# A change to a kernel

A Trainium2 kernel in Tile for eight cores. Each change is traced through the code before it is run; then its result is given, and at the end why.

## The inputs

From the reference program:

~~~python
D_MODEL = 1024
BATCH = 1
SEQ = 256
DEPTH = 2
HEAD_DIM = 64
N_GROUP_HEADS = D_MODEL // (4 * HEAD_DIM)
N_SB_HEADS = N_GROUP_HEADS
N_GLA_HEADS = N_GROUP_HEADS
N_DIL_HEADS = N_GROUP_HEADS
N_FOX_HEADS = N_GROUP_HEADS
N_MIX_HEADS = N_SB_HEADS + N_GLA_HEADS + N_DIL_HEADS + N_FOX_HEADS
GLA_KEY_DIM = HEAD_DIM // 2
GLA_GATE_RANK = 16
GLA_GATE_TAU = 16.0
GLA_CHUNK = 16
DIL_PAIRS = ((128, 1), (512, 4), (2048, 16))
DIL_BLOCK = 128
Q_BLOCK = 128
PEER_HEADS = 8
PEER_N_KEYS = 128
PEER_N_EXPERTS = PEER_N_KEYS * PEER_N_KEYS
PEER_QUERY_DIM = 256
PEER_TOPK = 16
PEER_TOKEN_BLOCK = 128
NORM_EPS = 1e-6
GROUP_W = N_GROUP_HEADS * HEAD_DIM
GLA_QK_W = N_GLA_HEADS * GLA_KEY_DIM
IN_SPLITS = (GROUP_W, GROUP_W, GROUP_W,
             GLA_QK_W, GLA_QK_W, GROUP_W, GROUP_W, GLA_GATE_RANK,
             GROUP_W, GROUP_W, GROUP_W,
             GROUP_W, GROUP_W, GROUP_W, N_FOX_HEADS)
PROJ_W = sum(IN_SPLITS)
_drawn_inputs = setup_float32
def setup_float32(seed: int = 0) -> dict:
    key = jax.random.key(0)
    ks = jax.random.split(key, 14)
    f32 = jnp.float32
    x = jax.random.normal(ks[0], (BATCH, SEQ, D_MODEL), f32)
    norm_mix_g = 1.0 + 0.02 * jax.random.normal(ks[1], (DEPTH, D_MODEL), f32)
    w_in = jax.random.normal(ks[2], (DEPTH, D_MODEL, PROJ_W), f32) * D_MODEL ** -0.5
    w_gla_up = jax.random.normal(ks[3], (DEPTH, GLA_GATE_RANK, GLA_QK_W), f32) * GLA_GATE_RANK ** -0.5
    b_gla = 0.1 * jax.random.normal(ks[4], (DEPTH, GLA_QK_W), f32)
    b_fox = 3.0 + 0.1 * jax.random.normal(ks[5], (DEPTH, N_FOX_HEADS), f32)
    head_norm_g = 1.0 + 0.02 * jax.random.normal(ks[6], (DEPTH, N_MIX_HEADS, HEAD_DIM), f32)
    w_out = jax.random.normal(ks[7], (DEPTH, N_MIX_HEADS * HEAD_DIM, D_MODEL), f32) * (N_MIX_HEADS * HEAD_DIM) ** -0.5
    norm_ffn_g = 1.0 + 0.02 * jax.random.normal(ks[8], (DEPTH, D_MODEL), f32)
    w_peer_q = jax.random.normal(ks[9], (DEPTH, D_MODEL, PEER_HEADS * PEER_QUERY_DIM), f32) * D_MODEL ** -0.5
    peer_sub_keys = jax.random.normal(ks[10], (DEPTH, PEER_HEADS, 2, PEER_N_KEYS, PEER_QUERY_DIM // 2), f32) * (PEER_QUERY_DIM // 2) ** -0.5
    peer_u = jax.random.normal(ks[11], (DEPTH, PEER_N_EXPERTS, D_MODEL), f32) * D_MODEL ** -0.5
    peer_v = 0.25 * jax.random.normal(ks[12], (DEPTH, PEER_N_EXPERTS, D_MODEL), f32)
    norm_final_g = 1.0 + 0.02 * jax.random.normal(ks[13], (D_MODEL,), f32)
    return {'x': x, 'norm_mix_g': norm_mix_g, 'w_in': w_in, 'w_gla_up': w_gla_up, 'b_gla': b_gla,
            'b_fox': b_fox, 'head_norm_g': head_norm_g, 'w_out': w_out, 'norm_ffn_g': norm_ffn_g,
            'w_peer_q': w_peer_q, 'peer_sub_keys': peer_sub_keys, 'peer_u': peer_u, 'peer_v': peer_v,
            'norm_final_g': norm_final_g}
def setup_float32(seed=0):
    import zlib
    import numpy as np
    out = dict(_drawn_inputs(seed))
    spreads = {}
    factors = {'b_gla': 3.005, 'norm_ffn_g': 2.881, 'norm_final_g': 2.754}
    for name, (base, spread) in spreads.items():
        noise = np.random.default_rng([zlib.crc32(name.encode()), seed]).standard_normal(out[name].shape)
        drawn = base * np.exp(spread * noise) if base else spread * noise
        out[name] = jnp.asarray(drawn.astype(out[name].dtype))
    for name, factor in factors.items():
        out[name] = (out[name] * factor).astype(out[name].dtype)
    return out
def setup_inputs():
    return {k: jnp.asarray(v).astype(jnp.bfloat16) for k, v in setup_float32(0).items()}
~~~

## The kernel

This version passes the check below. Parts that the changes do not touch are left out, as marked.

~~~python
from contextlib import ExitStack
import concourse.bass as bass
from concourse import mybir
from concourse.kernels.custom_comms import mesh
AX = ("core_a", "core_b", "hbm")
F16 = mybir.dt.float16
BF = mybir.dt.bfloat16
F32 = mybir.dt.float32
U32 = mybir.dt.uint32
I32 = mybir.dt.int32
A = mybir.AluOpType
ACT = mybir.ActivationFunctionType
XX = mybir.AxisListType.X
GROUPS = [list(range(8))]
NEG = -1.0e30
EPS = 1e-6
def input_shard_spec():
    return {
        "w_gla_up": (None, None, ("core_a", "core_b")),
        "b_gla": (None, ("core_a", "core_b")),
        "b_fox": (None, ("core_a", "core_b")),
        "w_peer_q": (None, None, AX),
        "peer_sub_keys": (None, AX, None, None, None),
        "peer_u": (None, AX, None),
        "peer_v": (None, AX, None),
    }
K1, K2, Q1, Q2, VV, RR, GQ, GK, FF, NC_ = 0, 128, 208, 336, 400, 656, 720, 848, 976, 1104
def kernel(tc, ins, outs):
    nc = tc.nc
    V, S, G, T = nc.vector, nc.scalar, nc.gpsimd, nc.tensor
    pid = nc.partition_id()
    hd = nc.snap(pid // 2, min_val=0, max_val=3) if hasattr(nc, "snap") else pid // 2
    qb = nc.snap(pid % 2, min_val=0, max_val=1) if hasattr(nc, "snap") else pid % 2
    with ExitStack() as st:
        cst = st.enter_context(tc.sbuf_pool(name="cst", bufs=1))
        sb = st.enter_context(tc.sbuf_pool(name="sb", bufs=1))
        ps = st.enter_context(tc.psum_pool(name="ps", bufs=6))
# ... lines 38 to 40 left out
        TABLE = "natural_log_exp_and_others"
        def bank(dt=F32, n=512):
            return ps.tile([128, n], dt, tag="b", name="b")
        xin = sb.tile([128, 2, 1024], BF, tag="fr", name="xin")
        nc.sync.dma_start(out=xin[:], in_=ins["x"][0].rearrange("(a p) d -> p a d", p=128))
        def load_win(l):
            w = sb.tile([128, 8, NC_], BF, tag="win", name="win")
            src = ins["w_in"][l].rearrange("(a p) c -> p a c", p=128)
            def ld(dst, col, width, stride):
                nc.sync.dma_start(out=w[:, :, dst:dst + width], in_=src[:, :, bass.ds(hd * stride + col, width)])
            ld(K1, 256, 64, 64)
            ld(K1 + 64, 1808, 64, 64)
            ld(K2, 2576, 64, 64)
            nc.sync.dma_start(out=w[:, :, K2 + 64:K2 + 80], in_=src[:, :, 1536:1552])
            ld(Q1, 0, 64, 64)
            ld(Q1 + 64, 1552, 64, 64)
            ld(Q2, 2320, 64, 64)
            ld(VV, 512, 64, 64)
            ld(VV + 64, 1024, 64, 64)
            ld(VV + 128, 2064, 64, 64)
            ld(VV + 192, 2832, 64, 64)
            ld(RR, 1280, 64, 64)
            ld(GQ, 768, 32, 32)
            ld(GK, 896, 32, 32)
            ld(FF, 3088, 1, 1)
            for r in range(1, 4):
                G.tensor_copy(out=w[:, :, GQ + 32 * r:GQ + 32 * r + 32], in_=w[:, :, GQ:GQ + 32])
                G.tensor_copy(out=w[:, :, GK + 32 * r:GK + 32 * r + 32], in_=w[:, :, GK:GK + 32])
            G.tensor_copy(out=w[:, :, FF + 1:FF + 128], in_=w[:, :, FF:FF + 1].to_broadcast([128, 8, 127]))
            return w
        gl = cst.tile([40, 128], BF, name="gl")
        nc.scalar.dma_start(out=gl[0:16, :], in_=ins["norm_mix_g"][:, :].flatten().rearrange("(a p) -> a p", p=128))
        nc.scalar.dma_start(out=gl[16:32, :], in_=ins["norm_ffn_g"][:, :].flatten().rearrange("(a p) -> a p", p=128))
        nc.scalar.dma_start(out=gl[32:40, :], in_=ins["norm_final_g"][:].rearrange("(a p) -> a p", p=128))
        wup = cst.tile([128, 2, 32], BF, name="wup")
        nc.scalar.dma_start(out=wup[64:80], in_=ins["w_gla_up"][:, :, :].rearrange("l r k -> r l k"))
        brow = cst.tile([128, 2, 33], BF, name="brow")
        nc.scalar.dma_start(out=brow[64:65, :, 0:32], in_=ins["b_gla"][:, :].unsqueeze(0))
        nc.scalar.dma_start(out=brow[64:65, :, 32:33], in_=ins["b_fox"][:, :].unsqueeze(0))
        hgr = cst.tile([128, 2, 4, 64], BF, name="hgr")
        for l in range(2):
            nc.scalar.dma_start(
                out=hgr[:, l],
                in_=ins["head_norm_g"][l].rearrange("(y h) c -> h y c", y=4)[bass.ds(hd, 1)].to_broadcast([128, 4, 64]),
            )
        win = [load_win(0), None]
        def load_wo(l):
            w = sb.tile([128, 4, 2, 1024], BF, tag="win", name="wo")
            src = ins["w_out"][l].rearrange("(a b h c) n -> b c h a n", a=2, b=2, h=4, c=64)
            for b in range(2):
                for a in range(2):
                    nc.sync.dma_start(out=w[64 * b:64 * b + 64, :, a, :], in_=src[b][:, :, a, :])
            return w
        def load_wq(l):
            w = sb.tile([128, 8, 256], BF, tag="wq", name="wq")
            nc.sync.dma_start(out=w[:], in_=ins["w_peer_q"][l].rearrange("(a p) c -> p a c", p=128))
            k = sb.tile([128, 2, 128], BF, tag="ky", name="ky")
            nc.sync.dma_start(out=k[:], in_=ins["peer_sub_keys"][l, 0].rearrange("c n d -> n c d"))
            return w, k
        wq, ky = load_wq(0)
        un = {}
        uTs = {}
        d0 = cst.tile([128, 128], F32, name="d0")
        G.iota(d0[:], pattern=[[-1, 128]], base=0, channel_multiplier=1, allow_small_or_imprecise_dtypes=True)
        idb = cst.tile([128, 128], BF, name="idb")
        V.tensor_scalar(out=idb[:], in0=d0[:], scalar1=0.0, scalar2=None, op0=A.is_equal)
        idh = cst.tile([128, 128], F16, name="idh")
        V.tensor_scalar(out=idh[:], in0=d0[:], scalar1=0.0, scalar2=None, op0=A.is_equal)
        onb = cst.tile([128, 256], BF, name="onb")
        V.memset(onb[:], 1.0)
        iof = cst.tile([128, 128], F16, name="iof")
        G.iota(iof[:], pattern=[[1, 128]], base=0, channel_multiplier=0, allow_small_or_imprecise_dtypes=True)
        ep1 = cst.tile([128, 1], F32, name="ep1")
        V.memset(ep1[:], 1024.0 * EPS)
        ep2 = cst.tile([128, 1], F32, name="ep2")
        V.memset(ep2[:], EPS)
        io16 = cst.tile([128, 16], F16, name="io16")
        V.tensor_copy(out=io16[:], in_=iof[:, 0:16])
        blk = cst.tile([128, 128], F16, name="blk")
        bl = sb.tile([128, 128], F32, tag="co", name="bl")
        bl2 = sb.tile([128, 128], F32, tag="eq", name="bl2")
        G.iota(bl[:], pattern=[[-16, 8], [0, 16]], base=0, channel_multiplier=1, allow_small_or_imprecise_dtypes=True)
        V.tensor_scalar(out=bl2[:], in0=bl[:], scalar1=0.0, scalar2=None, op0=A.is_ge)
        V.scalar_tensor_tensor(out=blk[:], in0=bl[:], scalar=15.0, in1=bl2[:], op0=A.is_le, op1=A.mult)
        S.preload_act_table_set(TABLE)
        pg = bank(BF, 1024)
        T.transpose(pg[:, 0:40], gl[:], idb[0:40, 0:40])
        g32 = cst.tile([128, 40], F32, name="g32")
        V.tensor_scalar(out=g32[:], in0=pg[:, 0:40], scalar1=32.0, scalar2=None, op0=A.mult)
        xT = sb.tile([128, 8, 256], F32, tag="xT", bufs=2, name="xT")
        for a in range(2):
            pt = bank(BF, 1024)
            for d in range(8):
                T.transpose(pt[:, 128 * d:128 * d + 128], xin[:, a, 128 * d:128 * d + 128], idb[:])
            (V.tensor_copy if a else S.copy)(
                out=xT[:, :, 128 * a:128 * a + 128], in_=pt[:].rearrange("p (d t) -> p d t", d=8))
        dl2 = sb.tile([128, 2, 256], F32, tag="gab", name="dl2")
        G.iota(dl2[:], pattern=[[128, 2], [-1, 256]], base=0, channel_multiplier=1, allow_small_or_imprecise_dtypes=True)
        dl = sb.tile([128, 256], F32, tag="zs", name="dl")
        V.tensor_copy(out=dl[:], in_=dl2[:, bass.ds(qb, 1), :].rearrange("p a s -> p (a s)"))
        mS = cst.tile([128, 256], F32, name="mS")
        V.tensor_scalar(out=mS[:], in0=dl[:], scalar1=0.0, scalar2=NEG, op0=A.is_le, op1=A.mult)
        mF = cst.tile([128, 256], F32, name="mF")
        V.tensor_scalar(out=mF[:], in0=dl[:], scalar1=0.0, scalar2=NEG, op0=A.is_lt, op1=A.mult)
        dp = sb.tile([128, 256], F32, tag="zF", name="dp")
        V.tensor_scalar(out=dp[:], in0=dl[:], scalar1=0.0, scalar2=None, op0=A.max)
        c1 = sb.tile([128, 256], F32, tag="zD", name="c1")
        V.tensor_scalar(out=c1[:], in0=dp[:], scalar1=128.0, scalar2=None, op0=A.is_le)
        di = sb.tile([128, 256], I32, tag="cum", name="di")
        V.tensor_copy(out=di[:], in_=dp[:])
        for r in (3, 15):
            c2 = sb.tile([128, 256], F32, tag="sa", name="c2")
            di2 = sb.tile([128, 256], I32, tag="cs", name="di2")
            V.tensor_scalar(out=di2[:], in0=di[:], scalar1=r, scalar2=None, op0=A.bitwise_and)
            V.tensor_scalar(out=c2[:], in0=di2[:], scalar1=0.0, scalar2=None, op0=A.is_equal)
            V.tensor_tensor(out=c1[:], in0=c1[:], in1=c2[:], op=A.add)
        cz = sb.tile([128, 256], F32, tag="bF", name="cz")
        V.tensor_scalar(out=cz[:], in0=c1[:], scalar1=0.0, scalar2=NEG, op0=A.is_equal, op1=A.mult)
        V.tensor_scalar(out=c1[:], in0=c1[:], scalar1=1.0, scalar2=None, op0=A.max)
        mD = cst.tile([128, 256], F32, name="mD")
        S.activation(out=mD[:], in_=c1[:], func=ACT.Ln)
        V.tensor_tensor(out=cz[:], in0=cz[:], in1=mF[:], op=A.add)
        V.tensor_tensor(out=mD[:], in0=mD[:], in1=cz[:], op=A.add)
        sl4 = cst.tile([128, 4], F32, name="sl4")
        for h in range(4):
            V.memset(sl4[:, h:h + 1], -(2.0 ** (-2.0 * (h + 1))))
        slp = cst.tile([128, 1], F32, name="slp")
        V.tensor_copy(out=slp[:], in_=sl4[:, bass.ds(hd, 1)])
        V.scalar_tensor_tensor(out=mD[:], in0=dp[:], scalar=slp[:], in1=mD[:], op0=A.mult, op1=A.add)
        ks2 = sb.tile([128, 2, 2, 128], F32, tag="gmn", name="ks2")
        G.iota(ks2[:], pattern=[[128, 2], [-128, 2], [1, 128]], base=0, channel_multiplier=-1,
               allow_small_or_imprecise_dtypes=True)
        mG = cst.tile([128, 2, 128], F32, name="mG")
        V.tensor_scalar(out=mG[:], in0=ks2[:, bass.ds(qb, 1)].rearrange("p a b t -> p (a b) t"), scalar1=0.0,
                        scalar2=None, op0=A.is_ge)
        mq = cst.tile([128, 2, 4, 16], F32, name="mq")
        V.memset(mq[:], 0.0)
        for g in range(4):
            V.memset(mq[32 * g:32 * g + 32, :, g, :], 32.0 ** -0.5)
        ones = cst.tile([128, 512], F32, name="ones")
        V.memset(ones[:], 1.0)
        rst = cst.tile([128, 2, 256], F32, name="rst")
        V.memset(rst[:], 1.0)
        V.memset(rst[:, 1, 0:1], 0.0)
        wup4 = cst.tile([128, 2, 4, 32], BF, name="wup4")
        br4 = cst.tile([128, 2, 2, 128], BF, name="br4")
        for l in range(2):
            V.tensor_copy(out=wup4[64:80, l], in_=wup[64:80, l].unsqueeze(1).to_broadcast([16, 4, 32]))
            V.tensor_copy(out=br4[64:65, l, 0].rearrange("p (r k) -> p r k", r=4),
                          in_=brow[64:65, l, 0:32].unsqueeze(1).to_broadcast([1, 4, 32]))
            V.tensor_copy(out=br4[64:65, l, 1], in_=brow[64:65, l, 32:33].to_broadcast([1, 128]))
        def load_u(l, i):
            u = sb.tile([128, 1024], BF, tag="un", bufs=4, name="un")
            nc.sync.dma_start(out=u[:], in_=ins["peer_u"][l, i * 128:i * 128 + 128])
            un[l, i] = u
        def flip_u(uT, l, i, act_only):
            pt = bank(BF, 1024)
            u = un.pop((l, i))
            for d in range(8):
                T.transpose(pt[:, 128 * d:128 * d + 128], u[:, 128 * d:128 * d + 128], idb[:])
            (V.tensor_copy if i % 2 and not act_only else S.copy)(out=uT[:, i].rearrange("p d e -> p (d e)"), in_=pt[:])
        def flips(l, n, act_only=False):
            if l > 1:
                return
            if l not in uTs:
                uTs[l] = [sb.tile([128, 16, 8, 128], BF, tag="uT", name="uT"), 0]
            uT, i0 = uTs[l]
            for i in range(i0, min(16, i0 + n)):
                flip_u(uT, l, i, act_only)
                if i + 4 < 16:
                    load_u(l, i + 4)
            uTs[l][1] = i0 + n
        def load_v(l):
            v = sb.tile([128, 16, 1024], BF, tag="vn", name="vn")
            for c in range(4):
                nc.sync.dma_start(
                    out=v[:, 4 * c:4 * c + 4],
                    in_=ins["peer_v"][l, c * 512:c * 512 + 512].rearrange("(i j) d -> j i d", j=128))
            return v
        def rms(x, gi, n=256):
            sq = sb.tile([128, 8, n], BF, tag="sq", name="sq")
            S.activation(out=sq[:, 0:4], in_=x[:, 0:4], func=ACT.Square)
            V.tensor_tensor(out=sq[:, 4:8], in0=x[:, 4:8], in1=x[:, 4:8], op=A.mult)
            pss = bank()
            for d in range(8):
                T.matmul(pss[:, 0:n], lhsT=onb[:, 0:128], rhs=sq[:, d], start=d == 0, stop=d == 7)
            rs = sb.tile([128, n], F32, tag="rs", name="rs")
            S.activation(out=rs[:], in_=pss[:, 0:n], func=ACT.Ln, bias=ep1[:])
            S.activation(out=rs[:], in_=rs[:], func=ACT.Exp, scale=-0.5)
            return rs
        def sumsq(pss, sq, x, dd):
            S.activation(out=sq[:, 2 * dd:2 * dd + 2], in_=x[:, 2 * dd:2 * dd + 2], func=ACT.Square)
            def mm():
                for d in (2 * dd, 2 * dd + 1):
                    T.matmul(pss[:, 0:256], lhsT=onb[:, 0:128], rhs=sq[:, d], start=d == 0, stop=d == 7)
            return mm
        def apply_norm(x, pss, gi):
            rs = sb.tile([128, 256], F32, tag="rs", name="rs")
            S.activation(out=rs[:], in_=pss[:, 0:256], func=ACT.Ln, bias=ep1[:])
            S.activation(out=rs[:], in_=rs[:], func=ACT.Exp, scale=-0.5)
            h = sb.tile([128, 8, 256], F16, tag="h", name="h")
            for d in range(8):
                V.scalar_tensor_tensor(out=h[:, d], in0=x[:, d], scalar=g32[:, gi + d:gi + d + 1], in1=rs[:],
                                       op0=A.mult, op1=A.mult)
            return h
        def norm(x, gi, piece=None):
            sq = sb.tile([128, 8, 256], BF, tag="sq", name="sq")
            pss = bank()
            for dd in range(4):
                if piece is not None:
                    piece(dd)
                sumsq(pss, sq, x, dd)()
            return apply_norm(x, pss, gi)
        def t64(tag, n=256, dt=F32, bufs=1):
            return sb.tile([128, n], dt, tag=tag, bufs=bufs, name=tag)
        def mixer(l, h, w, hook):
            hq = sb.tile([128, 8, 128], F16, tag="hq", name="hq")
            V.tensor_copy(out=hq[:], in_=h[:, :, bass.ds(qb * 128, 128)])
            def proj(out, col, m, rhs):
                for d in range(8):
                    T.matmul(out, lhsT=w[:, d, col:col + m], rhs=rhs[:, d], start=d == 0, stop=d == 7)
            pk2, pk1, pgk = bank(), bank(), bank()
            pgf = ps2.tile([128, 2, 512], F32, tag="g2", name="g2")
            for d in range(8):
                T.matmul(pk2[0:80, 0:256], lhsT=w[:, d, K2:K2 + 80], rhs=h[:, d], start=d == 0, stop=d == 7)
                T.matmul(pgf[:, 1, 0:256], lhsT=w[:, d, FF:FF + 128], rhs=h[:, d], start=d == 0, stop=False)
                T.matmul(pk1[:, 0:256], lhsT=w[:, d, K1:K1 + 128], rhs=h[:, d], start=d == 0, stop=d == 7)
                T.matmul(pgk[:, 0:256], lhsT=w[:, d, GK:GK + 128], rhs=h[:, d], start=d == 0, stop=d == 7)
            T.matmul(pgf[:, 1, 0:256], lhsT=br4[64:65, l, 1], rhs=onb[64:65, :], start=False, stop=True)
            k2 = sb.tile([128, 256], F16, tag="k2", name="k2")
            S.copy(out=k2[0:80], in_=pk2[0:80, 0:256])
            k1 = sb.tile([128, 256], F16, tag="k1", name="k1")
# ... lines 273 to 279 left out
            q1 = sb.tile([128, 128], F16, tag="q1", name="q1")
            V.tensor_scalar(out=q1[:], in0=pq[:, 0:128], scalar1=0.125, scalar2=None, op0=A.mult)
            q2 = sb.tile([128, 128], F16, tag="q2", name="q2")
# ... lines 283 to 296 left out
            gab = sb.tile([128, 2, 256], F32, tag="gab", name="gab")
            S.activation(out=gab[:], in_=pgf[:, :, 0:256], func=ACT.Abs)
            gmn = sb.tile([128, 2, 256], F32, tag="gmn", name="gmn")
# ... lines 300 to 303 left out
            cum = sb.tile([128, 2, 256], F32, tag="cum", name="cum")
# ... lines 305 to 313 left out
            cs = sb.tile([128, 257], F32, tag="cs", name="cs")
# ... lines 315 to 321 left out
            def softmax(pz, bias, tag):
                z = t64("z" + tag)
                V.tensor_tensor(out=z[:], in0=pz[:, 0:256], in1=bias, op=A.add)
                nm = t64("nm" + tag, 1)
                V.tensor_reduce(out=nm[:], in_=z[:], axis=XX, op=A.max, negate=True)
                p = t64("p" + tag, 256, F16)
                den = t64("dn" + tag, 1)
                S.activation(out=p[:], in_=z[:], func=ACT.Exp, bias=nm[:], accum_out=den[:])
                V.reciprocal(out=den[:], in_=den[:])
                return p, den
# ... lines 332 to 335 left out
            v = sb.tile([128, 2, 256], F16, tag="v", name="v")
# ... lines 337 to 348 left out
            ek = sb.tile([128, 2, 256], F32, tag="ek", name="ek")
            eq = sb.tile([128, 2, 64], F32, tag="eq", name="eq")
# ... lines 351 to 365 left out
            aG = sb.tile([128, 2, 128], F16, tag="aG", name="aG")
            V.tensor_tensor(out=aG[:], in0=pgs[:, 0:256].rearrange("p (a t) -> p a t", a=2), in1=mG[:], op=A.mult)
            def tr(p, tag):
                pt = bank(F16, 1024)
                for s in range(2):
                    T.transpose(pt[:, 128 * s:128 * s + 128], p[:, 128 * s:128 * s + 128], idh[:])
                o = sb.tile([128, 2, 128], F16, tag="t" + tag, name="t" + tag)
                S.copy(out=o[:].rearrange("p a t -> p (a t)"), in_=pt[:, 0:256])
                return o
            o = sb.tile([128, 4, 64], F32, tag="o", name="o")
# ... lines 376 to 383 left out
            oq = sb.tile([128, 4, 64], F32, tag="oq", name="oq")
# ... lines 385 to 391 left out
            oh = sb.tile([128, 4, 64], F16, tag="oh", name="oh")
# ... lines 393 to 397 left out
            oT = sb.tile([128, 256], F16, tag="oT", name="oT")
            S.copy(out=oT[:], in_=pt[:, 0:256])
            ev = sb.tile([128, 8, 256], F16, tag="ev", name="ev")
            mesh.tile_mesh_allgather_device(tc, ev[:], oT[:], "R p f -> S p R f", replica_groups=GROUPS)
            return ev
        def outproj(x, ev, w, gi):
            e5 = ev[:].rearrange("p (h q) (a t) -> p h q a t", q=2, a=2)
            x2 = sb.tile([128, 8, 256], F32, tag="xT", bufs=2, name="xT")
            sq = sb.tile([128, 8, 256], BF, tag="sq", name="sq")
            pss = bank()
            mm = None
            for dd in range(4):
                po = bank()
                for k in range(2):
                    d = 2 * dd + k
                    n = 0
                    for hh in range(4):
                        for a in range(2):
                            T.matmul(po[:, 256 * k:256 * k + 256], lhsT=w[:, hh, a, 128 * d:128 * d + 128],
                                     rhs=e5[:, hh, :, a, :], start=n == 0, stop=n == 7)
                            n += 1
                if mm is not None:
                    mm()
                V.tensor_tensor(out=x2[:, 2 * dd:2 * dd + 2], in0=x[:, 2 * dd:2 * dd + 2],
                                in1=po[:].rearrange("p (k t) -> p k t", k=2), op=A.add)
                mm = sumsq(pss, sq, x2, dd)
            mm()
            return x2, apply_norm(x2, pss, gi)
        def prep_keys(ky):
            pt = bank(BF, 1024)
            for c in range(2):
                T.transpose(pt[:, 128 * c:128 * c + 128], ky[:, c], idb[:])
            kT = sb.tile([128, 2, 128], BF, tag="kT", name="kT")
            V.tensor_copy(out=kT[:].rearrange("p c n -> p (c n)"), in_=pt[:, 0:256])
            return kT
        def route(h, wq, kT, during, after):
# ... lines 434 to 437 left out
            qT = sb.tile([128, 2, 256], F16, tag="qT", name="qT")
            for c in range(2):
                (V.tensor_copy if c else S.copy)(out=qT[:, c], in_=pq[c][:, 0:256])
            sc = sb.tile([128, 4, 128], F32, tag="gab", name="sc")
# ... lines 442 to 451 left out
            tv = sb.tile([128, 2, 2, 16], F32, tag="tv", name="tv")
            ti = sb.tile([128, 2, 2, 16], U32, tag="ti", name="ti")
            sc2 = sb.tile([128, 4, 128], F32, tag="gmn", name="sc2")
# ... lines 455 to 461 left out
            tf = sb.tile([128, 2, 2, 16], F16, tag="tf", name="tf")
            V.tensor_copy(out=tf[:], in_=ti[:])
            cd = sb.tile([128, 2, 16, 16], F32, tag="cum", name="cd")
            V.tensor_tensor(out=cd[:], in0=tv[:, 0].unsqueeze(3).to_broadcast([128, 2, 16, 16]),
                            in1=tv[:, 1].unsqueeze(2).to_broadcast([128, 2, 16, 16]), op=A.add)
            bv = sb.tile([128, 2, 16], F32, tag="bv", name="bv")
            bp = sb.tile([128, 2, 16], U32, tag="bp", name="bp")
            cd2 = sb.tile([128, 2, 256], F32, tag="ek", name="cd2")
# ... lines 470 to 476 left out
            rt = sb.tile([128, 3, 2, 16], F16, tag="rt", name="rt")
            V.tensor_tensor(out=rt[:, 2], in0=bv[:], in1=bv[:, :, 0:1].to_broadcast([128, 2, 16]), op=A.subtract)
            ab = sb.tile([128, 2, 2, 16], U32, tag="ab", name="ab")
            V.tensor_scalar(out=ab[:, 0], in0=bp[:], scalar1=4, scalar2=None, op0=A.logical_shift_right)
            V.tensor_scalar(out=ab[:, 1], in0=bp[:], scalar1=15, scalar2=None, op0=A.bitwise_and)
            af = sb.tile([128, 2, 2, 16], F16, tag="af", name="af")
            V.tensor_copy(out=af[:], in_=ab[:])
            eqm = sb.tile([128, 4, 16, 16], F16, tag="eqm", name="eqm")
            V.tensor_tensor(out=eqm[:], in0=af[:].rearrange("p c t k -> p (c t) k").unsqueeze(3).to_broadcast([128, 4, 16, 16]),
                            in1=io16[:].unsqueeze(1).unsqueeze(1).to_broadcast([128, 4, 16, 16]), op=A.is_equal)
            V.tensor_tensor(out=eqm[:], in0=eqm[:],
                            in1=tf[:].rearrange("p c t k -> p (c t) k").unsqueeze(2).to_broadcast([128, 4, 16, 16]), op=A.mult)
            with nc.allow_low_precision("sum of one small integer and zeros"):
                V.tensor_reduce(out=rt[:, 0:2].rearrange("p c t k -> p (c t) k"), in_=eqm[:], axis=XX, op=A.add)
            pt = bank(F16, 1024)
            for t in range(2):
                for q in range(3):
                    k = 3 * t + q
                    T.transpose(pt[0:16, 128 * k:128 * k + 128], rt[:, q, t], idh[:])
            sn = sb.tile([16, 8, 3, 32], F16, tag="sn", name="sn")
            for t in range(2):
                (V.tensor_copy if t else S.copy)(
                    out=sn[:, 4 * t:4 * t + 4].rearrange("p s q t -> p q s t"),
                    in_=pt[0:16, 384 * t:384 * t + 384].rearrange("p (q s t) -> p q s t", q=3, s=4))
            rv = sb.tile([128, 3, 32], F16, tag="rv", name="rv")
            mesh.tile_mesh_alltoall_device(tc, rv[:], sn[:], "R k S q t -> S (R k) q t", replica_groups=GROUPS)
            after()
            S.preload_act_table_set(TABLE)
            return rv
        def gates(rv, fill):
            ex = sb.tile([128, 32], F16, tag="ex", name="ex")
            S.activation(out=ex[:], in_=rv[:, 2], func=ACT.Exp)
            pz = bank()
            T.matmul(pz[:, 0:32], lhsT=blk[:], rhs=ex[:], start=True, stop=True)
            rf = sb.tile([128, 2, 32], F32, tag="rf", name="rf")
            V.tensor_copy(out=rf[:, 0], in_=rv[:, 0])
            ws = sb.tile([128, 8, 16, 32], F16, tag="ws", name="ws")
            for b in range(8):
                pw = bank()
                oj = sb.tile([128, 4, 128], F16, tag="oj", bufs=3, name="oj")
                V.tensor_tensor(out=oj[:], in0=iof[:].unsqueeze(1).to_broadcast([128, 4, 128]),
                                in1=rv[:, 1, 4 * b:4 * b + 4].unsqueeze(2).to_broadcast([128, 4, 128]), op=A.is_equal)
                if b == 0:
                    rz = sb.tile([128, 32], F32, tag="rz", name="rz")
                    V.reciprocal(out=rz[:], in_=pz[:, 0:32])
                    V.tensor_tensor(out=rf[:, 1], in0=ex[:], in1=rz[:], op=A.mult)
                for k in range(4):
                    t = 4 * b + k
                    oi = sb.tile([128, 128], F16, tag="oi", bufs=8, name="oi")
                    (G if t % 8 in (2, 5, 7) else V).tensor_scalar(
                        out=oi[:], in0=iof[:], scalar1=rf[:, 0, t:t + 1], scalar2=rf[:, 1, t:t + 1],
                        op0=A.is_equal, op1=A.mult)
                    T.matmul(pw[:, 128 * k:128 * k + 128], lhsT=oj[:, k], rhs=oi[:], start=True, stop=True)
                S.copy(out=ws[:, :, :, 4 * b:4 * b + 4].rearrange("p s i t -> p t (s i)"),
                       in_=pw[:].rearrange("p (t e) -> p t e", t=4))
                if b in (1, 2, 3, 4, 5, 6):
                    fill(1)
            wr = sb.tile([128, 8, 16, 32], F16, tag="wr", name="wr")
            mesh.tile_mesh_alltoall_device(tc, wr[:].rearrange("p s i t -> p s (i t)"),
                                           ws[:].rearrange("p s i t -> p s (i t)"), replica_groups=GROUPS)
            fill(4)
            return wr
        def u_side(ac, h, uT, lo, hi):
            for ii in range(lo, hi):
                pa = bank()
                for k in range(2):
                    i = 2 * ii + k
                    for d in range(8):
                        T.matmul(pa[:, 256 * k:256 * k + 256], lhsT=uT[:, i, d], rhs=h[:, d], start=d == 0, stop=d == 7)
                S.activation(out=ac[:, 2 * ii:2 * ii + 2].rearrange("p k t -> p (k t)"), in_=pa[:], func=ACT.Gelu)
        def v_side(ac, wr, v, last, fill):
            gt = sb.tile([128, 16, 256], F16, tag="ws", name="gt")
            for i in range(16):
                V.tensor_tensor(out=gt[:, i].rearrange("p (r t) -> p r t", r=8),
                                in0=ac[:, i].rearrange("p (r t) -> p r t", r=8), in1=wr[:, :, i, :], op=A.mult)
            fs = sb.tile([128, 8, 256], F16, tag="ev", name="fs")
            def evac(dd, p, k, n):
                eng = V.tensor_copy if dd % 2 else S.copy
                d = 2 * dd + k
                if last:
                    eng(out=fs[:].rearrange("p s (d t) -> p d s t", d=8)[:, d:d + n],
                        in_=p.rearrange("p (d s t) -> p d s t", d=n, s=8))
                else:
                    eng(out=fs[:, d:d + n].rearrange("p d t -> p (d t)"), in_=p)
            def mm(p, d, i):
                T.matmul(p, lhsT=v[:, i, 128 * d:128 * d + 128], rhs=gt[:, i], start=i == 0, stop=i == 15)
            pf = [bank() for _ in range(4)]
            for i in range(16):
                for d in range(4):
                    mm(pf[d][:, 0:256], d, i)
            for d in range(4):
                evac(d // 2, pf[d][:, 0:256], d % 2, 1)
            for dd in (2, 3):
                p = bank()
                for k in range(2):
                    for i in range(16):
                        mm(p[:, 256 * k:256 * k + 256], 2 * dd + k, i)
                evac(dd, p[:], 0, 2)
            fr = sb.tile([128, 8, 256], F16, tag="fr", name="fr")
            mesh.tile_mesh_alltoall_device(tc, fr[:], fs[:], replica_groups=GROUPS)
            fill(6)
            t4 = sb.tile([128, 4, 256], F16, tag="t4", name="t4")
            V.tensor_tensor(out=t4[:], in0=fr[:, 0:4], in1=fr[:, 4:8], op=A.add)
            V.tensor_tensor(out=t4[:, 0:2], in0=t4[:, 0:2], in1=t4[:, 2:4], op=A.add)
            f1 = sb.tile([128, 256], F16, tag="f1", name="f1")
            V.tensor_tensor(out=f1[:], in0=t4[:, 0], in1=t4[:, 1], op=A.add)
            return f1
        for i in range(4):
            load_u(0, i)
        h = norm(xT, 0)
        w_cur = win[0]
        for l in range(2):
            box = {}
            def hook(k, l=l):
                if k == 0:
                    box["wo"] = load_wo(l)
                    if l == 0:
                        flips(0, 6)
                    else:
                        box["v"] = load_v(1)
                elif l == 0:
                    flips(0, 6)
            ev = mixer(l, h, w_cur, hook)
            if l == 0:
                flips(0, 4)
                box["v"] = load_v(0)
            kT = prep_keys(ky)
            xT, h2 = outproj(xT, ev, box["wo"], 16 + 8 * l)
            ac = sb.tile([128, 16, 256], F16, tag="ac", name="ac")
            uT = uTs[l][0]
            def during(l=l, h2=h2, ac=ac, uT=uT):
                if l == 0:
                    box["win"] = load_win(1)
                    for i in range(4):
                        load_u(1, i)
                    box["wq"] = load_wq(1)
                u_side(ac, h2, uT, 0, 7)
            rv = route(h2, wq, kT, during, lambda: u_side(ac, h2, uT, 7, 8))
            def fill(n, l=l):
                if l == 0:
                    flips(1, n, act_only=True)
            wr = gates(rv, fill)
            f1 = v_side(ac, wr, box["v"], l == 1, fill)
            if l == 0:
                w_cur = box["win"]
                wq, ky = box["wq"]
                fe = sb.tile([128, 8, 256], F16, tag="ws", name="fe")
                mesh.tile_mesh_allgather_device(tc, fe[:], f1[:], "R p f -> S p R f", replica_groups=GROUPS)
                x3 = sb.tile([128, 8, 256], F32, tag="xT", bufs=2, name="xT")
                def piece(dd, xT=xT, x3=x3):
                    d = slice(2 * dd, 2 * dd + 2)
                    V.tensor_tensor(out=x3[:, d], in0=xT[:, d], in1=fe[:, d], op=A.add)
                h = norm(x3, 8, piece)
                xT = x3
        xf = sb.tile([128, 8, 32], F32, tag="xf", name="xf")
        V.tensor_tensor(out=xf[:], in0=xT[:, :, bass.ds(pid * 32, 32)], in1=f1[:].rearrange("p (d t) -> p d t", d=8),
                        op=A.add)
        rs = rms(xf, 32, 32)
        V.tensor_tensor(out=xf[:], in0=xf[:], in1=rs[:].unsqueeze(1).to_broadcast([128, 8, 32]), op=A.mult)
        xb = sb.tile([128, 8, 32], BF, tag="xb", name="xb")
        V.tensor_tensor(out=xb[:], in0=xf[:], in1=g32[:, 32:40].unsqueeze(2).to_broadcast([128, 8, 32]), op=A.mult)
        pt = bank(BF, 1024)
        for d in range(8):
            T.transpose(pt[0:32, 128 * d:128 * d + 128], xb[:, d], idb[:])
        yo = sb.tile([32, 1024], BF, tag="t4", name="yo")
        V.tensor_copy(out=yo[:], in_=pt[0:32, :])
        ye = sb.tile([32, 8, 1024], BF, tag="win", name="ye")
        mesh.tile_mesh_allgather_device(tc, ye[:], yo[:], "R p f -> S p R f", replica_groups=GROUPS)
        nc.sync.dma_start(out=outs[0][0].rearrange("(r p) d -> p r d", r=8), in_=ye[:])
~~~

## The check

Each version is built for the chip and then run in the instruction-level simulator with its race detector on. The run must end, and the outputs must be finite and agree with the reference within bounds. A version can fail by a data race, a semaphore race, a deadlock, NaN or inf, wrong values, a read of memory that it has not written, or a refusal by the build. The simulator fills memory that was never written with NaN and refuses most reads of bytes that still belong to an earlier tile. Tile gives a tile its slot at its first write; tiles of one tag take their slots in the order in which the code first writes them, while other ready work may be reordered; a deadlock over slots is found when the kernel is built. The race detector takes semaphore waits and drains, with what follows from them, as order. Queue order serves between TensorE's matmuls and transposes, except in the row-tile case below; on another engine it does not order a compute instruction's write after an earlier compute instruction's read, whatever the distance. It also counts as data races, when nothing orders them, two engines on one PSUM bank and 32-partition quadrant, reads included; two matmuls from different row tiles of one tiling mode into one bank and quadrant; and two Pool instructions in which different Q7 cores both read or both write the same 16 partitions, the cores being counted from each operand's start partition. A wait on an engine's compute instruction covers its earlier compute instructions. Most reads of SBUF or PSUM bytes last written under another tensor's name are refused, padding included.

## Change 1, to the kernel above

~~~diff
--- before.py
+++ after.py
@@ -116,17 +116,7 @@
         V.memset(ep2[:], EPS)
         io16 = cst.tile([128, 16], F16, name="io16")
         V.tensor_copy(out=io16[:], in_=iof[:, 0:16])
-        blk = cst.tile([128, 128], F16, name="blk")
-        bl = sb.tile([128, 128], F32, tag="co", name="bl")
-        bl2 = sb.tile([128, 128], F32, tag="eq", name="bl2")
-        G.iota(bl[:], pattern=[[-16, 8], [0, 16]], base=0, channel_multiplier=1, allow_small_or_imprecise_dtypes=True)
-        V.tensor_scalar(out=bl2[:], in0=bl[:], scalar1=0.0, scalar2=None, op0=A.is_ge)
-        V.scalar_tensor_tensor(out=blk[:], in0=bl[:], scalar=15.0, in1=bl2[:], op0=A.is_le, op1=A.mult)
         S.preload_act_table_set(TABLE)
-        pg = bank(BF, 1024)
-        T.transpose(pg[:, 0:40], gl[:], idb[0:40, 0:40])
-        g32 = cst.tile([128, 40], F32, name="g32")
-        V.tensor_scalar(out=g32[:], in0=pg[:, 0:40], scalar1=32.0, scalar2=None, op0=A.mult)
         xT = sb.tile([128, 8, 256], F32, tag="xT", bufs=2, name="xT")
         for a in range(2):
             pt = bank(BF, 1024)
@@ -134,85 +124,33 @@
                 T.transpose(pt[:, 128 * d:128 * d + 128], xin[:, a, 128 * d:128 * d + 128], idb[:])
             (V.tensor_copy if a else S.copy)(
                 out=xT[:, :, 128 * a:128 * a + 128], in_=pt[:].rearrange("p (d t) -> p d t", d=8))
-        dl2 = sb.tile([128, 2, 256], F32, tag="gab", name="dl2")
-        G.iota(dl2[:], pattern=[[128, 2], [-1, 256]], base=0, channel_multiplier=1, allow_small_or_imprecise_dtypes=True)
-        dl = sb.tile([128, 256], F32, tag="zs", name="dl")
-        V.tensor_copy(out=dl[:], in_=dl2[:, bass.ds(qb, 1), :].rearrange("p a s -> p (a s)"))
-        mS = cst.tile([128, 256], F32, name="mS")
-        V.tensor_scalar(out=mS[:], in0=dl[:], scalar1=0.0, scalar2=NEG, op0=A.is_le, op1=A.mult)
-        mF = cst.tile([128, 256], F32, name="mF")
-        V.tensor_scalar(out=mF[:], in0=dl[:], scalar1=0.0, scalar2=NEG, op0=A.is_lt, op1=A.mult)
-        dp = sb.tile([128, 256], F32, tag="zF", name="dp")
-        V.tensor_scalar(out=dp[:], in0=dl[:], scalar1=0.0, scalar2=None, op0=A.max)
-        c1 = sb.tile([128, 256], F32, tag="zD", name="c1")
-        V.tensor_scalar(out=c1[:], in0=dp[:], scalar1=128.0, scalar2=None, op0=A.is_le)
-        di = sb.tile([128, 256], I32, tag="cum", name="di")
-        V.tensor_copy(out=di[:], in_=dp[:])
-        for r in (3, 15):
-            c2 = sb.tile([128, 256], F32, tag="sa", name="c2")
-            di2 = sb.tile([128, 256], I32, tag="cs", name="di2")
-            V.tensor_scalar(out=di2[:], in0=di[:], scalar1=r, scalar2=None, op0=A.bitwise_and)
-            V.tensor_scalar(out=c2[:], in0=di2[:], scalar1=0.0, scalar2=None, op0=A.is_equal)
-            V.tensor_tensor(out=c1[:], in0=c1[:], in1=c2[:], op=A.add)
-        cz = sb.tile([128, 256], F32, tag="bF", name="cz")
-        V.tensor_scalar(out=cz[:], in0=c1[:], scalar1=0.0, scalar2=NEG, op0=A.is_equal, op1=A.mult)
-        V.tensor_scalar(out=c1[:], in0=c1[:], scalar1=1.0, scalar2=None, op0=A.max)
-        mD = cst.tile([128, 256], F32, name="mD")
-        S.activation(out=mD[:], in_=c1[:], func=ACT.Ln)
-        V.tensor_tensor(out=cz[:], in0=cz[:], in1=mF[:], op=A.add)
-        V.tensor_tensor(out=mD[:], in0=mD[:], in1=cz[:], op=A.add)
-        sl4 = cst.tile([128, 4], F32, name="sl4")
-        for h in range(4):
-            V.memset(sl4[:, h:h + 1], -(2.0 ** (-2.0 * (h + 1))))
-        slp = cst.tile([128, 1], F32, name="slp")
-        V.tensor_copy(out=slp[:], in_=sl4[:, bass.ds(hd, 1)])
-        V.scalar_tensor_tensor(out=mD[:], in0=dp[:], scalar=slp[:], in1=mD[:], op0=A.mult, op1=A.add)
-        ks2 = sb.tile([128, 2, 2, 128], F32, tag="gmn", name="ks2")
-        G.iota(ks2[:], pattern=[[128, 2], [-128, 2], [1, 128]], base=0, channel_multiplier=-1,
-               allow_small_or_imprecise_dtypes=True)
-        mG = cst.tile([128, 2, 128], F32, name="mG")
-        V.tensor_scalar(out=mG[:], in0=ks2[:, bass.ds(qb, 1)].rearrange("p a b t -> p (a b) t"), scalar1=0.0,
-                        scalar2=None, op0=A.is_ge)
-        mq = cst.tile([128, 2, 4, 16], F32, name="mq")
-        V.memset(mq[:], 0.0)
-        for g in range(4):
-            V.memset(mq[32 * g:32 * g + 32, :, g, :], 32.0 ** -0.5)
-        ones = cst.tile([128, 512], F32, name="ones")
-        V.memset(ones[:], 1.0)
-        rst = cst.tile([128, 2, 256], F32, name="rst")
-        V.memset(rst[:], 1.0)
-        V.memset(rst[:, 1, 0:1], 0.0)
-        wup4 = cst.tile([128, 2, 4, 32], BF, name="wup4")
-        br4 = cst.tile([128, 2, 2, 128], BF, name="br4")
-        for l in range(2):
-            V.tensor_copy(out=wup4[64:80, l], in_=wup[64:80, l].unsqueeze(1).to_broadcast([16, 4, 32]))
-            V.tensor_copy(out=br4[64:65, l, 0].rearrange("p (r k) -> p r k", r=4),
-                          in_=brow[64:65, l, 0:32].unsqueeze(1).to_broadcast([1, 4, 32]))
-            V.tensor_copy(out=br4[64:65, l, 1], in_=brow[64:65, l, 32:33].to_broadcast([1, 128]))
         def load_u(l, i):
             u = sb.tile([128, 1024], BF, tag="un", bufs=4, name="un")
             nc.sync.dma_start(out=u[:], in_=ins["peer_u"][l, i * 128:i * 128 + 128])
             un[l, i] = u
-        def flip_u(uT, l, i, act_only):
+        def flip_u(uT, l, i, on):
             pt = bank(BF, 1024)
             u = un.pop((l, i))
+            uT[i] = sb.tile([128, 8, 128], BF, tag=f"uT{i}", name=f"uT{i}")
             for d in range(8):
                 T.transpose(pt[:, 128 * d:128 * d + 128], u[:, 128 * d:128 * d + 128], idb[:])
-            (V.tensor_copy if i % 2 and not act_only else S.copy)(out=uT[:, i].rearrange("p d e -> p (d e)"), in_=pt[:])
-        def flips(l, n, act_only=False):
+            (V.tensor_copy if on == "dve" or (i % 2 and not on) else S.copy)(out=uT[i][:].rearrange("p d e -> p (d e)"), in_=pt[:])
+        def flips(l, n, on=None):
             if l > 1:
                 return
             if l not in uTs:
-                uTs[l] = [sb.tile([128, 16, 8, 128], BF, tag="uT", name="uT"), 0]
+                uTs[l] = [[None] * 16, 0]
             uT, i0 = uTs[l]
             for i in range(i0, min(16, i0 + n)):
-                flip_u(uT, l, i, act_only)
+                flip_u(uT, l, i, on)
                 if i + 4 < 16:
                     load_u(l, i + 4)
             uTs[l][1] = i0 + n
-        def load_v(l):
-            v = sb.tile([128, 16, 1024], BF, tag="vn", name="vn")
-            for c in range(4):
+        def load_v(l, gate, lo=0, hi=4, v=None):
+            if v is None:
+                v = sb.tile([128, 16, 1024], BF, tag="vn", name="vn")
+            G.tensor_copy(out=v[:, 4 * lo:4 * hi:4, 0:1], in_=gate[:, 0:hi - lo].unsqueeze(2))
+            for c in range(lo, hi):
                 nc.sync.dma_start(
                     out=v[:, 4 * c:4 * c + 4],
                     in_=ins["peer_v"][l, c * 512:c * 512 + 512].rearrange("(i j) d -> j i d", j=128))
@@ -534,7 +472,7 @@
             wr = sb.tile([128, 8, 16, 32], F16, tag="wr", name="wr")
             mesh.tile_mesh_alltoall_device(tc, wr[:].rearrange("p s i t -> p s (i t)"),
                                            ws[:].rearrange("p s i t -> p s (i t)"), replica_groups=GROUPS)
-            fill(4)
+            fill(0)
             return wr
         def u_side(ac, h, uT, lo, hi):
             for ii in range(lo, hi):
@@ -542,7 +480,7 @@
                 for k in range(2):
                     i = 2 * ii + k
                     for d in range(8):
-                        T.matmul(pa[:, 256 * k:256 * k + 256], lhsT=uT[:, i, d], rhs=h[:, d], start=d == 0, stop=d == 7)
+                        T.matmul(pa[:, 256 * k:256 * k + 256], lhsT=uT[i][:, d], rhs=h[:, d], start=d == 0, stop=d == 7)
                 S.activation(out=ac[:, 2 * ii:2 * ii + 2].rearrange("p k t -> p (k t)"), in_=pa[:], func=ACT.Gelu)
         def v_side(ac, wr, v, last, fill):
             gt = sb.tile([128, 16, 256], F16, tag="ws", name="gt")
@@ -574,7 +512,7 @@
                 evac(dd, p[:], 0, 2)
             fr = sb.tile([128, 8, 256], F16, tag="fr", name="fr")
             mesh.tile_mesh_alltoall_device(tc, fr[:], fs[:], replica_groups=GROUPS)
-            fill(6)
+            fill(5)
             t4 = sb.tile([128, 4, 256], F16, tag="t4", name="t4")
             V.tensor_tensor(out=t4[:], in0=fr[:, 0:4], in1=fr[:, 4:8], op=A.add)
             V.tensor_tensor(out=t4[:, 0:2], in0=t4[:, 0:2], in1=t4[:, 2:4], op=A.add)
@@ -583,38 +521,111 @@
             return f1
         for i in range(4):
             load_u(0, i)
+        pg = bank(BF, 1024)
+        T.transpose(pg[:, 0:40], gl[:], idb[0:40, 0:40])
+        g32 = cst.tile([128, 40], F32, name="g32")
+        V.tensor_scalar(out=g32[:], in0=pg[:, 0:40], scalar1=32.0, scalar2=None, op0=A.mult)
         h = norm(xT, 0)
+        blk = cst.tile([128, 128], F16, name="blk")
+        bl = sb.tile([128, 128], F32, tag="co", name="bl")
+        bl2 = sb.tile([128, 128], F32, tag="eq", name="bl2")
+        G.iota(bl[:], pattern=[[-16, 8], [0, 16]], base=0, channel_multiplier=1, allow_small_or_imprecise_dtypes=True)
+        V.tensor_scalar(out=bl2[:], in0=bl[:], scalar1=0.0, scalar2=None, op0=A.is_ge)
+        V.scalar_tensor_tensor(out=blk[:], in0=bl[:], scalar=15.0, in1=bl2[:], op0=A.is_le, op1=A.mult)
+        dl2 = sb.tile([128, 2, 256], F32, tag="gab", name="dl2")
+        G.iota(dl2[:], pattern=[[128, 2], [-1, 256]], base=0, channel_multiplier=1, allow_small_or_imprecise_dtypes=True)
+        dl = sb.tile([128, 256], F32, tag="zs", name="dl")
+        V.tensor_copy(out=dl[:], in_=dl2[:, bass.ds(qb, 1), :].rearrange("p a s -> p (a s)"))
+        mS = cst.tile([128, 256], F32, name="mS")
+        V.tensor_scalar(out=mS[:], in0=dl[:], scalar1=0.0, scalar2=NEG, op0=A.is_le, op1=A.mult)
+        mF = cst.tile([128, 256], F32, name="mF")
+        V.tensor_scalar(out=mF[:], in0=dl[:], scalar1=0.0, scalar2=NEG, op0=A.is_lt, op1=A.mult)
+        dp = sb.tile([128, 256], F32, tag="zF", name="dp")
+        V.tensor_scalar(out=dp[:], in0=dl[:], scalar1=0.0, scalar2=None, op0=A.max)
+        c1 = sb.tile([128, 256], F32, tag="zD", name="c1")
+        V.tensor_scalar(out=c1[:], in0=dp[:], scalar1=128.0, scalar2=None, op0=A.is_le)
+        di = sb.tile([128, 256], I32, tag="cum", name="di")
+        V.tensor_copy(out=di[:], in_=dp[:])
+        for r in (3, 15):
+            c2 = sb.tile([128, 256], F32, tag="sa", name="c2")
+            di2 = sb.tile([128, 256], I32, tag="cs", name="di2")
+            V.tensor_scalar(out=di2[:], in0=di[:], scalar1=r, scalar2=None, op0=A.bitwise_and)
+            V.tensor_scalar(out=c2[:], in0=di2[:], scalar1=0.0, scalar2=None, op0=A.is_equal)
+            V.tensor_tensor(out=c1[:], in0=c1[:], in1=c2[:], op=A.add)
+        cz = sb.tile([128, 256], F32, tag="bF", name="cz")
+        V.tensor_scalar(out=cz[:], in0=c1[:], scalar1=0.0, scalar2=NEG, op0=A.is_equal, op1=A.mult)
+        V.tensor_scalar(out=c1[:], in0=c1[:], scalar1=1.0, scalar2=None, op0=A.max)
+        mD = cst.tile([128, 256], F32, name="mD")
+        S.activation(out=mD[:], in_=c1[:], func=ACT.Ln)
+        V.tensor_tensor(out=cz[:], in0=cz[:], in1=mF[:], op=A.add)
+        V.tensor_tensor(out=mD[:], in0=mD[:], in1=cz[:], op=A.add)
+        sl4 = cst.tile([128, 4], F32, name="sl4")
+        for y in range(4):
+            V.memset(sl4[:, y:y + 1], -(2.0 ** (-2.0 * (y + 1))))
+        slp = cst.tile([128, 1], F32, name="slp")
+        V.tensor_copy(out=slp[:], in_=sl4[:, bass.ds(hd, 1)])
+        V.scalar_tensor_tensor(out=mD[:], in0=dp[:], scalar=slp[:], in1=mD[:], op0=A.mult, op1=A.add)
+        ks2 = sb.tile([128, 2, 2, 128], F32, tag="gmn", name="ks2")
+        G.iota(ks2[:], pattern=[[128, 2], [-128, 2], [1, 128]], base=0, channel_multiplier=-1,
+               allow_small_or_imprecise_dtypes=True)
+        mG = cst.tile([128, 2, 128], F32, name="mG")
+        V.tensor_scalar(out=mG[:], in0=ks2[:, bass.ds(qb, 1)].rearrange("p a b t -> p (a b) t"), scalar1=0.0,
+                        scalar2=None, op0=A.is_ge)
+        mq = cst.tile([128, 2, 4, 16], F32, name="mq")
+        V.memset(mq[:], 0.0)
+        for g in range(4):
+            V.memset(mq[32 * g:32 * g + 32, :, g, :], 32.0 ** -0.5)
+        ones = cst.tile([128, 512], F32, name="ones")
+        V.memset(ones[:], 1.0)
+        rst = cst.tile([128, 2, 256], F32, name="rst")
+        V.memset(rst[:], 1.0)
+        V.memset(rst[:, 1, 0:1], 0.0)
+        wup4 = cst.tile([128, 2, 4, 32], BF, name="wup4")
+        br4 = cst.tile([128, 2, 2, 128], BF, name="br4")
+        for l in range(2):
+            V.tensor_copy(out=wup4[64:80, l], in_=wup[64:80, l].unsqueeze(1).to_broadcast([16, 4, 32]))
+            V.tensor_copy(out=br4[64:65, l, 0].rearrange("p (r k) -> p r k", r=4),
+                          in_=brow[64:65, l, 0:32].unsqueeze(1).to_broadcast([1, 4, 32]))
+            V.tensor_copy(out=br4[64:65, l, 1], in_=brow[64:65, l, 32:33].to_broadcast([1, 128]))
         w_cur = win[0]
         for l in range(2):
-            box = {}
+            box = {"v": box1} if l else {}
             def hook(k, l=l):
                 if k == 0:
-                    box["wo"] = load_wo(l)
                     if l == 0:
-                        flips(0, 6)
+                        flips(0, 4, "dve")
+                        box["wo"] = load_wo(0)
                     else:
-                        box["v"] = load_v(1)
+                        box["wo"] = load_wo(1)
+                        flips(1, 5, "dve")
                 elif l == 0:
                     flips(0, 6)
             ev = mixer(l, h, w_cur, hook)
             if l == 0:
-                flips(0, 4)
-                box["v"] = load_v(0)
+                flips(0, 6)
             kT = prep_keys(ky)
             xT, h2 = outproj(xT, ev, box["wo"], 16 + 8 * l)
             ac = sb.tile([128, 16, 256], F16, tag="ac", name="ac")
             uT = uTs[l][0]
+            if l == 0:
+                box["v"] = load_v(0, xT[:, 7])
+            else:
+                load_v(1, xT[:, 7], 2, 4, box["v"])
             def during(l=l, h2=h2, ac=ac, uT=uT):
                 if l == 0:
                     box["win"] = load_win(1)
                     for i in range(4):
                         load_u(1, i)
                     box["wq"] = load_wq(1)
-                u_side(ac, h2, uT, 0, 7)
-            rv = route(h2, wq, kT, during, lambda: u_side(ac, h2, uT, 7, 8))
+                u_side(ac, h2, uT, 0, 5)
+            rv = route(h2, wq, kT, during, lambda: u_side(ac, h2, uT, 5, 6))
             def fill(n, l=l):
-                if l == 0:
-                    flips(1, n, act_only=True)
+                if n == 0:
+                    S.preload_act_table_set("gelu_and_others")
+                    u_side(ac, h2, uT, 6, 8)
+                    S.preload_act_table_set(TABLE)
+                elif l == 0:
+                    flips(1, n, on="act")
             wr = gates(rv, fill)
             f1 = v_side(ac, wr, box["v"], l == 1, fill)
             if l == 0:
@@ -627,6 +638,7 @@
                     d = slice(2 * dd, 2 * dd + 2)
                     V.tensor_tensor(out=x3[:, d], in0=xT[:, d], in1=fe[:, d], op=A.add)
                 h = norm(x3, 8, piece)
+                box1 = load_v(1, x3[:, 7], 0, 2)
                 xT = x3
         xf = sb.tile([128, 8, 32], F32, tag="xf", name="xf")
         V.tensor_tensor(out=xf[:], in0=xT[:, :, bass.ds(pid * 32, 32)], in1=f1[:].rearrange("p (d t) -> p d t", d=8),
~~~

### Trace

1. The diff, hunk by hunk.
 - Head of setup: the `blk`/`bl`/`bl2` block and the `pg`/`g32` block are cut (re-added later).
 - After `xT`: the masks, `slp`, `mG`, `mq`, `ones`, `rst`, `wup4`, `br4` are cut (re-added later). `flip_u` makes one tile per i with tag `uT{i}`, [128,8,128] bf16. `flips` takes `on`. `load_v` takes `gate, lo, hi, v` and adds a GpSimd copy into `v`.
 - `gates`: `fill(4)` becomes `fill(0)`.
 - `u_side`: `uT[:, i, d]` becomes `uT[i][:, d]`.
 - `v_side`: `fill(6)` becomes `fill(5)`.
 - Main loop: `g32` comes before `norm`, the constants after it; new flip counts; `load_v(0)` after `outproj`; `load_v(1)` in two halves; `u_side` split 0–5, 5–6, 6–8; table switches around the last part.
 - End of layer 0: `box1 = load_v(1, x3[:, 7], 0, 2)`.

2. Are the moved constants written before their first reader? `norm(xT, 0)` reads `onb`, `ep1` and `g32`. The first two stay in the head, and `g32` is written just above the call by `V.tensor_scalar(out=g32[:], ...)`. The others have their printed uses in `mixer` (`br4`, `mG`) and `gates` (`blk`), both called after the moved block. Closures look names up at call time, so definitions below the `def` lines are in time. Some of `mixer` is left out, but it too runs only after the block.

3. Does a moved Python name clobber something? `h` is now the normed tile when the block runs, and the old loop was `for h in range(4)`. The new text is `for y in range(4)`, so `h` survives until `mixer(l, h, w_cur, hook)`. The block also assigns `dl`, `dp`, `c1`, `c2`, `di`, `cz`, and loops over `r`, `g`, `l`; `l` is reset by the main loop. None is needed with an older value.

4. Scratch tags in the moved block: `co`, `eq`, `gab`, `zs`, `zF`, `zD`, `cum`, `sa`, `cs`, `bF`, `gmn`. `norm` uses `sq`, `rs`, `h` and a bank. The sets are disjoint, and the block's order among its own tiles is unchanged, ahead of every mixer tile of those tags.

5. SBUF: the old `uT` was 16·8·128·2 = 32768 B per partition; sixteen tiles of 8·128·2 = 2048 B make 32768 B. No other tag grows.

6. Flip counts, layer 0. The hook is called from left-out lines, so its call count is not visible. The old counts 6 (k = 0), 6 (other k), 4 cover 16 with two calls; the new ones are 4 + 6 + 6 = 16. Three calls also cover 16, through `min(16, i0 + n)`. First trip i = 0 flips u0, then loads u4 into its slot; i = 11 loads u15; i = 12..15 load nothing. All are flipped before `uT = uTs[l][0]` is read by `u_side`.

7. Flip counts, layer 1. `fill(1)` for b = 1..6 gives i = 0..5. `fill(0)` takes the `n == 0` branch and flips nothing. `fill(5)` gives 6..10, loading u10..u14. The layer 1 hook gives `flips(1, 5, "dve")`, i = 11..15, where i = 11 loads u15 into the slot u11 released. The sum is 6 + 5 + 5 = 16. In layer 1, `fill` with n > 0 does nothing.

8. Can a layer 1 flip overwrite a layer 0 `uT{i}` still to be read? Layer 0 reads i = 0..9 in `during`, 10 and 11 in `after`, 12..15 in `fill(0)`. The layer 1 tiles written before `fill(0)` are 0..5, whose readers come earlier in the code. Tags 6..10 follow in `fill(5)`, tags 11..15 in the next mixer. So no old tile is touched after its successor takes the slot. The lists differ too: `[[None] * 16, 0]` is built per layer, and `uT` in the main loop still names layer 0's list while `flips` rebinds only its own local.

9. Is there a cycle through `load_wo(1)` and u15? In layer 1, `load_wo(1)` waits for the `win` slot, hence for all projections reading `win`; u15's load follows it in the code. That load has its own tag: for its slot it needs only u11's flip, whose data was loaded during layer 0. The later banks of tag `b` wait for flip 15's first write, which needs u15 alone. The old layer 0 hook, with `load_wo` followed by six flips, carried the same dependence in u4 and u5.

10. `load_v` shapes. For lo, hi = 0, 4: `v[:, 0:16:4, 0:1]` names rows 0, 4, 8, 12, [128,4,1]; `gate[:, 0:4].unsqueeze(2)` is [128,4,1]. For 0, 2: rows 0 and 4 against [128,2,1]. For 2, 4: `8:16:4` is 8 and 12, again two. `gate` is `xT[:, 7]` or `x3[:, 7]`, [128,256] fp32 in SBUF, so the Pool engine may read it; the Trainium skill's PSUM page bars GpSimd only from PSUM. Output step is 4·1024 = 4096 elements, inside the 16-bit step. The partition dim steps one row from partition 0, so every core keeps its own partitions.

11. Does the gate value leak into the result, or race with the DMA? Each DMA writes `v[:, 4 * c:4 * c + 4]` whole, covering the marked element of row 4c. It overlaps the Pool write in the same tile, so Tile places a completion wait between them. Coverage: layer 0 c = 0..3; layer 1 c = 0, 1 from `box1`, then c = 2, 3 with the same `v` passed in. All 16 rows are written before `v_side` reads `v[:, i, ...]`.

12. Slots for `vn` and `xT`. Layer 1's `v` is first written after `v_side` of layer 0, whose matmuls free the old one. `x3[:, 7]` is written by `piece(3)` inside `norm`, before the gate copy. The gate copies are tracked readers of x2 and x3; the next `xT` tile of the same slot waits for them, and they wait only for earlier work. No cycle appears.

13. `ac` coverage: `u_side` ranges 0–5, 5–6, 6–8 give ii = 0..7, rows 0..15. `fill(0)` runs before `gates` returns, in both layers, since its test precedes the test on `l`. `v_side` then reads all 16 rows. Defaults and closures (`ac`, `h2`, `uT`) hold the current layer.

14. Activation tables: the last Gelu part stands between `preload_act_table_set("gelu_and_others")` and a return to `TABLE`. The set name is one the skill's ScalarE page lists, and that page says a missing load is normally prevented by a compiler pass. Copies are filler in every set, so the evacuations in `v_side` are unaffected.

15. Copy engines in flips: "dve" selects `V.tensor_copy`, "act" `S.copy`, None alternates. Each reads a whole bank tile after its eight transposes, of 2-byte elements, 128 wide and aligned. DVE writes SBUF, which is legal. Each `pt` is its own bank, so besides TensorE, whose transposes come first, no second engine meets it there.

16. Weighing. No fault emerged on the printed lines. The riskiest new access is the Pool copy into `v` under the gate, closed by the full DMA cover of `v[:, 4 * c:4 * c + 4]`; next is the per-i reuse of `uT{i}`, closed by the flip counts 6, 0, 5, 5 against `u_side` ranges. What remains is the unseen hook placement and acceptance of a stepped slice. The forecast is that the version passes.

Verdict before the run: it passes the check (chance of passing: 87 in 100).

### Result

The version passed the check.

## Why change 1 passed

A near version deadlocked:

~~~text
concourse.bass_interp.DeadlockException: Deadlock detected!
Tile uT_1151 (needed by I-1161, InstTensorCopy from kernel.py::136) is waiting for a slot of tag 'uT' (without tag= or offset=, a tile's tag is its name) of pool 'sb' (bufs=1); all of that tag's slots are held by uT_437.
Tile b_1236 (needed by I-1237, InstMatmult from kernel.py::135) is waiting for a slot of tag 'b' (without tag= or offset=, a tile's tag is its name) of pool 'ps' (bufs=6); all of that tag's slots are held by b_1152, b_1164, b_1180, b_1192, b_1208, b_1220.
[cut]
~~~

From that version to this one:

~~~diff
--- before.py
+++ after.py
@@ -132,12 +132,13 @@
             pt = bank(BF, 1024)
             u = un.pop((l, i))
+            uT[i] = sb.tile([128, 8, 128], BF, tag=f"uT{i}", name=f"uT{i}")
             for d in range(8):
                 T.transpose(pt[:, 128 * d:128 * d + 128], u[:, 128 * d:128 * d + 128], idb[:])
-            (V.tensor_copy if on == "dve" or (i % 2 and not on) else S.copy)(out=uT[:, i].rearrange("p d e -> p (d e)"), in_=pt[:])
+            (V.tensor_copy if on == "dve" or (i % 2 and not on) else S.copy)(out=uT[i][:].rearrange("p d e -> p (d e)"), in_=pt[:])
         def flips(l, n, on=None):
             if l > 1:
                 return
             if l not in uTs:
-                uTs[l] = [sb.tile([128, 16, 8, 128], BF, tag="uT", name="uT"), 0]
+                uTs[l] = [[None] * 16, 0]
             uT, i0 = uTs[l]
             for i in range(i0, min(16, i0 + n)):
@@ -480,5 +481,5 @@
                     i = 2 * ii + k
                     for d in range(8):
-                        T.matmul(pa[:, 256 * k:256 * k + 256], lhsT=uT[:, i, d], rhs=h[:, d], start=d == 0, stop=d == 7)
+                        T.matmul(pa[:, 256 * k:256 * k + 256], lhsT=uT[i][:, d], rhs=h[:, d], start=d == 0, stop=d == 7)
                 S.activation(out=ac[:, 2 * ii:2 * ii + 2].rearrange("p k t -> p (k t)"), in_=pa[:], func=ACT.Gelu)
         def v_side(ac, wr, v, last, fill):
~~~

Change 1 moves the last Gelu part into `fill(0)`: `u_side(ac, h2, uT, 6, 8)` reads layer 0 rows 12..15 after the six `fill(1)` calls have flipped layer 1 rows 0..5. This is where it could most easily have broken. `tag=f"uT{i}"` keeps it right: rows 0..5 take only slots whose layer 0 readers, in `during`, already come earlier in the code, and rows 12..15 stay in their own slots until read.

The near version had one tile of tag `uT` with one slot. Its message says the copy I-1161 waits for that slot, held by `uT_437`. That is layer 0's tile, whose last reader is `fill(0)`. The flip copy could not run, so its bank `b_1152` stayed held. All six `b` banks ended up held and `b_1236` waited. The message is cut there. By the stated rule that tiles of one tag are first written in code order, the bank `pa` of `fill(0)` comes after `b_1236`, which closes the cycle. The other five held banks are likely the later `pw` and flip tiles queued behind; the printed part does not say what holds each. In the kernel before the change, all of `u_side` ended in `after`, before `gates`, so the single `uT` tile was free by then.

On a chip. No chip run of this version is shown, and a pass in the simulator leaves that open.

The trace in hindsight. Step 8 decided it: layer 0 reads rows 0..9, then 10 and 11, then 12..15 in `fill(0)`, while layer 1 writes only 0..5 before that. The flip counts recount to 16 in both layers (4 + 6 + 6; 6 + 5 + 5). Step 9 overstates one point: flip 15's first write does not need `u15` alone, since it also needs a free bank of tag `b`. Step 8 closes the slot reuse without naming the bank cycle that a single `uT` slot would bring; step 16 ranks it second, behind the gate copy. Steps 2, 6 and 9 leaned on lines left out of `mixer`; the pass settles the hook placement, the u15 load and the acceptance of the stepped slice, in the simulator.

To carry over. When reads of a single-slot tile move later in the code, past the first write of its successor, check that the successor's slot can be freed without banks the waiting writers already hold; splitting the tile by row with one tag each removes the cycle where each row's readers come earlier.
